# A change to a kernel

A Trainium2 kernel in raw Bass. Each change is traced through the code before it is run; then its result is given, and at the end why.

## The inputs

From the reference program:

~~~python
D_MODEL = 1024
BATCH = 1
SEQ = 256
DEPTH = 1
GDN_HEADS = 8
GDN_DK = 128
GDN_DV = 128
GDN_CONV = 4
GDN_CHUNK = 64
NSA_HEADS = 8
NSA_GROUPS = 2
NSA_DH = 128
CMP_BLOCK = 32
CMP_STRIDE = 16
CMP_HIDDEN = 256
SEL_BLOCK = 64
SEL_TOPN = 16
WINDOW = 512
NSA_Q_BLOCK = 32
FORCE_BONUS = 1000.0
REL_BUCKETS = 32
REL_MAX_DIST = 1024
FFN_HIDDEN = ((8 * D_MODEL + 3 * 256 - 1) // (3 * 256)) * 256
NORM_EPS = 1e-6
GDN_QK_W = GDN_HEADS * GDN_DK
GDN_V_W = GDN_HEADS * GDN_DV
NSA_W = NSA_HEADS * NSA_DH
NSA_KV_W = NSA_GROUPS * NSA_DH
IN_SPLITS = (GDN_QK_W, GDN_QK_W, GDN_V_W, GDN_V_W, GDN_HEADS, GDN_HEADS,
             NSA_W, 6 * NSA_KV_W, 3 * NSA_HEADS, 2 * D_MODEL)
IN_WIDTH = sum(IN_SPLITS)
kernel_name = "hybrid_gdn_nsa_gated_merge_swiglu"
_drawn_inputs = setup_inputs
def setup_inputs(seed: int = 0) -> dict:
    key = jax.random.key(seed)
    ks = jax.random.split(key, 21)
    L = DEPTH
    f32 = jnp.float32
    def nrm(k, shape, scale):
        return jax.random.normal(k, shape, f32) * scale
    dt = jnp.exp(jax.random.uniform(ks[5], (L, GDN_HEADS), f32, math.log(1e-3), math.log(1e-1)))
    return {
        "x": nrm(ks[0], (BATCH, SEQ, D_MODEL), 1.0),
        "norm1_w": 1.0 + nrm(ks[1], (L, D_MODEL), 0.02),
        "w_in": nrm(ks[2], (L, D_MODEL, IN_WIDTH), D_MODEL ** -0.5),
        "conv_w": nrm(ks[3], (L, GDN_CONV, 2 * GDN_QK_W + GDN_V_W), GDN_CONV ** -0.5),
        "a_log": jnp.log(jax.random.uniform(ks[4], (L, GDN_HEADS), f32, 1.0, 16.0)),
        "dt_bias": dt + jnp.log(-jnp.expm1(-dt)),
        "gdn_norm_w": 1.0 + nrm(ks[6], (L, GDN_DV), 0.02),
        "cmp_pe": nrm(ks[7], (L, 2, CMP_BLOCK, NSA_DH), 0.02),
        "cmp_w1": nrm(ks[8], (L, 2, CMP_BLOCK * NSA_DH, CMP_HIDDEN), (CMP_BLOCK * NSA_DH) ** -0.5),
        "cmp_w2": nrm(ks[9], (L, 2, CMP_HIDDEN, NSA_DH), CMP_HIDDEN ** -0.5),
        "q_norm_w": 1.0 + nrm(ks[10], (L, NSA_DH), 0.02),
        "k_norm_w": 1.0 + nrm(ks[11], (L, 3, NSA_DH), 0.02),
        "rel_bias": nrm(ks[12], (REL_BUCKETS, NSA_HEADS), 0.5),
        "w_proj_a": nrm(ks[13], (L, GDN_V_W, D_MODEL), GDN_V_W ** -0.5),
        "w_proj_b": nrm(ks[14], (L, NSA_W, D_MODEL), NSA_W ** -0.5),
        "w_out": nrm(ks[15], (L, D_MODEL, D_MODEL), D_MODEL ** -0.5),
        "norm2_w": 1.0 + nrm(ks[16], (L, D_MODEL), 0.02),
        "w_gate": nrm(ks[17], (L, D_MODEL, FFN_HIDDEN), D_MODEL ** -0.5),
        "w_up": nrm(ks[18], (L, D_MODEL, FFN_HIDDEN), D_MODEL ** -0.5),
        "w_down": nrm(ks[19], (L, FFN_HIDDEN, D_MODEL), FFN_HIDDEN ** -0.5),
    }
def setup_inputs(seed=0):
    import zlib
    import numpy as np
    out = dict(_drawn_inputs(seed))
    spreads = {}
    factors = {'norm1_w': 4.28,
     'gdn_norm_w': 8.0,
     'cmp_pe': 43.521,
     'q_norm_w': 8.0,
     'k_norm_w': 8.0,
     'norm2_w': 13.517,
     'rel_bias': 4.98}
    for name, (base, spread) in spreads.items():
        noise = np.random.default_rng([zlib.crc32(name.encode()), seed]).standard_normal(out[name].shape)
        drawn = base * np.exp(spread * noise) if base else spread * noise
        out[name] = jnp.asarray(drawn.astype(out[name].dtype))
    for name, factor in factors.items():
        out[name] = (out[name] * factor).astype(out[name].dtype)
    return out
~~~

## The kernel

This version passes the check below. Parts that the changes do not touch are left out, as marked.

~~~python
import math
from contextlib import ExitStack
import concourse.bass as bass
import numpy as np
from concourse import mybir
D_MODEL, SEQ = 1024, 256
HEADS, DH = 8, 128
GROUPS = 2
CMP_BLOCK, CMP_STRIDE, CMP_HIDDEN = 32, 16, 256
NCMP = SEQ // CMP_STRIDE - CMP_BLOCK // CMP_STRIDE + 1
CONV = 4
REL_BUCKETS, REL_MAX_DIST = 32, 1024
FFN = ((8 * D_MODEL + 3 * 256 - 1) // (3 * 256)) * 256
EPS = 1e-6
P = 128
# ... lines 16 to 18 left out
LEVELS = int(math.log2(P))
NEG = -1e30
# ... lines 21 to 46 left out
CHUNKS = weight_chunks()
# ... lines 48 to 60 left out
    elif _k not in NO_BANK:
# ... lines 62 to 76 left out
SUB = 16
# ... lines 78 to 80 left out
for _l in range(FIRST_LEVEL, LEVELS):
    STAGES += [f"X{_l}"] + ([f"Y{_l}", f"T{_l}"] if _l < LEVELS - 1 else [f"Z{_l}"])
STAGES += ["w0", "s1", "v1", "o1", "ot"]
NB = 4
GRING = 3
RSQ_A, RSQ_B = 0.703952253, 2.38924456
RSQ_C = 1.0 / (RSQ_A * 3.0 / 8.0) ** 2
def stage_use(name, b):
    return NB * STAGES.index(name) + b
# ... lines 90 to 96 stand in the diff
    where = CHUNKS[n] + (half,) if n < len(CHUNKS) else None
    return [STAGE_AT[where]] if where in STAGE_AT else []
EARLY_SPLIT = {AT["cmpk", 0]: AT["nq", 0], AT["nq", 1]: AT["nq", 2], AT["nq", 3]: AT["ks", 0], AT["kw", 0]: AT["vs", 0],
# ... lines 100 to 118 left out
def slot_misc(n, half):
    return [m for m, where in MISC_SLOTS.items() if where == (n, half)]
MIX_TURNS = {AT["mgb", 2]: 0, AT["wo", 0]: 1}
def slot_units(n, half):
    i = 2 * n + half - FIRST_UNIT
# ... lines 124 to 130 stand in the diff
    with ctx:
        KB = 1024
        base = 16512
# ... lines 134 to 140 left out
        def own(name, shape, dt=f32):
            n = int(np.prod(shape[1:])) * (1 if dt == u8 else 4)
            return at(name, take(n), shape, dt)
# ... lines 144 to 153 left out
        sel4 = at("sel4", yb_at + 8 * KB, [P, 32])
# ... lines 155 to 162 left out
        kT, qT, vT, kn, ET, AXb, ATb, Db, DTb = (ar(i, n) for i, n in enumerate(
# ... lines 164 to 188 left out
        kc = at("kc", z_at + 2 * KB, [NCMP, GROUPS, DH])
# ... lines 190 to 194 left out
        bias_g = own("bias_g", [P, HEADS, SEQ])
# ... lines 196 to 203 left out
        cmp2 = at("cmp2", pt_at + 2 * KB, [P, 2, 2, DH])
# ... lines 205 to 209 left out
        wsm_hi = at("wsm_hi", pt_at, [P, KT, NSMALL], f32r)
        wsm_lo = at("wsm_lo", pt_at + 1280, [P, KT, NSMALL], f32r)
# ... lines 212 to 218 stand in the diff
        ones_sq = ar(8, "ones_sq", (P, P))
        cols_a = ar(8, "cols_a", (P, CONV * 24), off=512)
        levels = own("levels", [P, 2 * LEVELS, P], u8)
        onehot = at("onehot", sc_at + 2560, [REL_BUCKETS + 1, 384])
        relb = own("relb", [REL_BUCKETS + 1, HEADS])
        bias_v = at("bias_v", pt_at + 2560, [HEADS, 384])
        cols_b = own("cols_b", [P, NROWS])
        small = own("small", [P, TT, NSMALL])
        rowvalid = own("rowvalid", [P, 1])
# ... lines 228 to 230 left out
        col = {n: col_all[:, j] for j, n in enumerate(col_names)}
        two = lambda n: col_all[:, col_names.index(n):col_names.index(n) + 2].rearrange("p a h t -> p (a h t)")
        gates = own("gates", [P, TT, 3 * HEADS])
        ksum = own("ksum", [P, 8])
        kr = own("kr", [P, 8])
        wk = own("wk", [P, 3])
        zw = own("zw", [P, 1])
        warm = own("warm", [P, 1])
        scol = {n: own("s_" + n, [P, 8]) for n in ("c", "d", "x", "nm", "se", "fac")}
        xs = own("xs", [P, TT, 3])
        kcT = own("kcT", [P, GROUPS, 32])
# ... lines 242 to 248 stand in the diff
        raw_in = [sem(f"raw_in{i}") for i in range(NRAW + 1)]
        hi_done, lo_done = sem("hi_done"), sem("lo_done")
        first_hi, first_lo, second_lo = sem("first_hi"), sem("first_lo"), sem("second_lo")
# ... lines 252 to 257 stand in the diff
        vec_in, ident_in, const_in, levels_in, small_in, misc_in = sem("vec_in"), sem("ident_in"), sem("const_in"), sem("levels_in"), sem("small_in"), sem("misc_in")
        bias_out, bias_in = sem("bias_out"), sem("bias_in")
        csum_mm, csum_out, csum_tr = sem("csum_mm"), sem("csum_out"), sem("csum_tr")
# ... lines 261 to 263 left out
        pre_pe, pre_dve, pre_act = sem("pre_pe"), sem("pre_dve"), sem("pre_act")
        xss, xn_done = sem("xss"), sem("xn_done")
        tr_ready, h_hi_done, h_lo_done = sem("tr_ready"), sem("h_hi_done"), sem("h_lo_done")
        conv_acc, conv_done, conv_sq = (sem(n) for n in ("conv_acc", "conv_done", "conv_sq"))
        cols_ready, rk_ready, rq_ready, rn_ready = sem("cols_ready"), sem("rk_ready"), sem("rq_ready"), sem("rn_ready")
        g_mm = sem("g_mm")
        g_out = [sem(f"g_out{i}") for i in range(GRING)]
        et_ready, kf_ready, ss_ready, on_ready = (sem(n) for n in (
# ... lines 272 to 276 left out
        stage_cols, flat_zero = sem("stage_cols"), sem("flat_zero")
        fac_ready, vc_zero = sem("fac_ready"), sem("vc_zero")
        cmp2_in, et_scaled = sem("cmp2_in"), sem("et_scaled")
# ... lines 280 to 347 left out
        def wait_use(eng, name, b):
            u = stage_use(name, b)
            eng.wait_ge(g_out[u % GRING], u // GRING + 1)
# ... lines 351 to 357 left out
        def problems(t, b):
            return t[:, 4 * b:4 * b + 4, :]
# ... lines 360 to 364 left out
        def pcol(name, b):
            return col[name][:, 2 * b:2 * b + 2, :].rearrange("p h t -> p (h t)")
        def wide_col(name, b):
            return pcol(name, b).unsqueeze(2).to_broadcast([P, 4, P])
        block = ctx.enter_context(nc.Block())
        @block.sync
        def _(sp):
            for t in range(TT):
                sp.dma_start(x_sb[:, t, :], x[0, t * P:(t + 1) * P, :]).then_inc(x_tile[t], 16)
            sp.dma_start(ident[:], c_ident).then_inc(ident_in, 16)
            def load_chunk(n):
                m = RAW_BEFORE[n]
                if m is None and n in AHEAD:
                    sp.wait_ge(csum_mm, 2)
                if m is not None:
                    if m in SPLIT_NO:
                        sp.wait_ge(hi_done, SPLIT_NO[m] + 1)
                        wait_lo(sp, SPLIT_NO[m])
                    else:
                        sp.wait_ge(half_done, 2 * m + 2)
                for where, src in chunk_source(n):
                    r = raw[RAW_OF[n]]
                    dst = r[:, :, where] if where is not None else r[:].rearrange("p k c -> p (k c)").rearrange("p (k c) -> p k c", k=src.shape[1])
                    sp.dma_start(dst, src).then_inc(raw_in[RAW_OF[n]], 16)
            for k, landed in ((slice(0, KT // 2), raw_first), (slice(KT // 2, KT), raw_in[0])):
                sp.dma_start(raw[0][:, k, :], chunk_source(0)[0][1][:, k, :]).then_inc(landed, 16)
# ... lines 391 to 397 stand in the diff
            sp.dma_start(wsm[:, :, 2 * HEADS:], wi[:, :, NGATE:NGATE + 3 * HEADS]).then_inc(small_in, 16)
            for n in range(3, len(CHUNKS)):
                load_chunk(n)
            for i in range(4):
                sp.wait_ge(fin, i + 1)
                t, c = i // 2, i % 2
                sp.dma_start(out[0].rearrange("(t p) d -> p t d", p=P)[:, t, c * 512:(c + 1) * 512],
                             out_sb[:, t, c * 512:(c + 1) * 512]).then_inc(out_done, 16)
            sp.wait_ge(out_done, 64)
        @block.gpsimd
        def _(pool):
            nc.gpsimd.memset(ones[:], 1.0).then_inc(ones_set, 1)
            nc.gpsimd.memset(ones_sq[:], 1.0).then_inc(ones_set, 1)
# ... lines 411 to 415 left out
            pool.dma_start(onehot[:], c_onehot).then_inc(misc_in, 16)
            pool.dma_start(rowvalid[:], c_rowvalid).then_inc(misc_in, 16)
            pool.dma_start(par[:, 0, :], a_log[0:1, :].to_broadcast([P, HEADS])).then_inc(misc_in, 16)
            pool.dma_start(par[:, 1, :], dt_bias[0:1, :].to_broadcast([P, HEADS])).then_inc(misc_in, 16)
            nc.gpsimd.memset(flat[:], 0.0).then_inc(flat_zero, 1)
            pool.wait_ge(hi_done, 1)
            nc.gpsimd.tensor_tensor(w_lo[0][:, KT // 2:, :], raw[0][:, KT // 2:, :], w_hi[0][:, KT // 2:, :].bitcast(f32),
                                    ALU.subtract).then_inc(second_lo, 1)
            for k in range(8):
                pool.wait_ge(conv_done, k + 1)
                if k == 4:
                    pool.wait_ge(csum_mm, 1)
# ... lines 428 to 453 stand in the diff
                nc.gpsimd.tensor_tensor(problems(kn, b), problems(kn, b), wide_col("kf", b), ALU.mult).then_inc(kf_ready, 1)
            rows = lambda t, s: t[s * SUB:(s + 1) * SUB, :, s * SUB:(s + 1) * SUB]
            cells = lambda d, s: bass.AP(d.tensor, s * 16 * SUB * SUB, [[SUB, SUB], [SUB * SUB, 16], [1, SUB]])
            for b in range(NB):
                wait_use(pool, "gram", b)
            for s in range(NSUB):
# ... lines 460 to 465 stand in the diff
            pool.wait_ge(solved, 1)
            pool.dma_start(sub_d, sub_t[:]).then_inc(sub_back, 16)
            pool.wait_ge(solved, 2)
            pool.dma_start(sub_dt, sub_tt[:]).then_inc(sub_back, 16)
            pool.wait_ge(sub_back, 32)
            pool.wait_ge(d_init, 2)
            for s in range(NSUB):
                pool.dma_start(rows(Db, s), cells(sub_d, s)).then_inc(diag_in, 16)
                pool.dma_start(rows(DTb, s), cells(sub_dt, s)).then_inc(diag_in, 16)
            pool.wait_ge(m_out, TURN_KW + 1)
            nc.gpsimd.memset(vcz[:], 0.0).then_inc(vc_zero, 1)
            def scale_o(b):
                pool.wait_ge(of_ready, 1)
                nc.gpsimd.tensor_tensor(problems(kT, b), problems(kT, b), wide_col("of", b), ALU.mult).then_inc(o_scaled, 1)
                pool.wait_ge(o_scaled, b + 1)
                pool.wait_ge(zs_done, 2 if b < NB // 2 else 4)
# ... lines 482 to 487 left out
        def _(act):
            count = [0]
            def link(ins):
                count[0] += 1
                ins.then_inc(act_step, 1)
                act.wait_ge(act_step, count[0])
# ... lines 494 to 513 left out
            nc.scalar.activation(xn_sb[:, 1, 512:], x_sb[:, 1, 512:], ACT.Copy, scale=scol["x"][:, 5:6]).then_inc(xn_done, 1)
            act.wait_ge(raw_first, 16)
            nc.scalar.activation(w_hi[0][:, 0:KT // 2, :], raw[0][:, 0:KT // 2, :], ACT.Copy).then_inc(first_hi, 1)
            for k in range(KT):
# ... lines 518 to 521 left out
                if k == 0:
                    act.wait_ge(pre_dve, 2)
                nc.scalar.activation(h_hi[:, k, :], ps[2 + k // 2][:, (k % 2) * SEQ:(k % 2 + 1) * SEQ], ACT.Copy,
                                     scale=cols_b[:, ROW_N1 + k:ROW_N1 + k + 1]).then_inc(h_hi_done, 1)
# ... lines 526 to 531 left out
            def small_gates():
                act.wait_ge(cols_ready, 1)
                link(nc.scalar.activation(col["t0"][:], col["t0"][:], ACT.Exp))
                act.wait_ge(misc_in, 80)
                nc.scalar.activation(par[:, 0, :], par[:, 0, :], ACT.Exp)
                nc.scalar.activation(col["t0"][:], col["t0"][:], ACT.Ln, bias=ones[:, 0:1]).then_inc(pre_act, 1)
            def decay_factors():
                act.wait_ge(cols_ready, 2)
                nc.scalar.activation(col["eg"][:], col["gc"][:], ACT.Exp)
# ... lines 541 to 546 stand in the diff
                    for half, (part, copied_one) in enumerate(((gsum, gside), (usum, uside))):
                        act.wait_ge(half_done, 2 * n + 1 + half)
                        if i >= 2:
# ... lines 550 to 566 left out
                if kind in ("gk", "gq", "gv"):
                    k = {"gk": 0, "gq": 4, "gv": 8}[kind] + i
                    if k >= 2:
                        act.wait_ge(conv_done, k - 1)
                    else:
                        act.wait_ge(pre_dve, 1)
# ... lines 573 to 575 left out
                    for a in range(2):
# ... lines 577 to 579 left out
                        ins = nc.scalar.activation(cacc[k % 2][:, a, :], part, ACT.Copy, scale=tap(k, a, CONV - 1))
# ... lines 581 to 597 left out
            def evacuate_wide(n, t):
                kind, i = CHUNKS[n]
                j = i - 1 + t
                if kind == "gz":
# ... lines 602 to 608 left out
                    nc.scalar.activation(gates_t[t][:].rearrange("p a c -> p (a c)"), stream_ps[(BANK_USE[n] + t) % 2][:],
                                         ACT.Tanh, scale=0.5).then_inc(zt, 1)
                if kind in ("mga", "mgb"):
# ... lines 612 to 616 left out
                    nc.scalar.activation(gates_t[t][:].rearrange("p a c -> p (a c)"), stream_ps[(BANK_USE[n] + t) % 2][:],
                                         ACT.Tanh, scale=0.5).then_inc(mg_done, 1)
            def split_mix(c):
                for b in (2 * c, 2 * c + 1):
                    act.wait_ge(mix_turned, b + 1)
                    nc.scalar.activation(mix_hi[:, 2 * b:2 * b + 2, :].rearrange("p k c -> p (k c)"), ps[2 + b][:], ACT.Copy, scale=0.5).then_inc(mix_hi_done, 1)
            def evacuate_late(n):
                kind, i = CHUNKS[n]
                if kind == "wo" and i >= 1:
# ... lines 626 to 630 left out
                    for t in range(TT):
                        act.wait_ge(x1_done, t + 1 if i == 1 else i + 1)
                        c = slice(0, 2 * CW) if i == 1 else slice(i * CW, (i + 1) * CW)
# ... lines 634 to 637 left out
                        act.wait_ge(half_done, 2 * AT["dn", (i - 4) // 2] + 1 + i % 2)
                    nc.scalar.activation(g_hi[i % 4][:], gu[i % 2][:], ACT.Copy).then_inc(g_hi_done, 1)
            def conv_step(k):
# ... lines 641 to 655 stand in the diff
                        nc.scalar.activation(problems(dst, b)[:, :, c], b4[:, :, c], ACT.Copy).then_inc(done, 1)
                    elif name == "w0":
                        act.wait_ge(g_mm, u + 1)
                        link(nc.scalar.activation(problems(AXb, b)[:, 0:4:2, :], b4[:, 0:2, :], ACT.Copy))
                        nc.scalar.activation(problems(Db, b)[:, 1:4:2, :], b4[:, 2:4, :], ACT.Copy, scale=-1.0).then_inc(done, 1)
                    elif name == "v1":
                        act.wait_ge(g_mm, u + 1)
                        link(nc.scalar.activation(problems(AXb, b)[:, 1:4:2, :], b4[:, 0:2, :], ACT.Copy))
                        for hh in range(2):
                            h = 2 * b + hh
                            ins = nc.scalar.activation(problems(Db, b)[:, 2 * hh + 1, :], b4[:, 2 + hh, :], ACT.Copy,
                                                       scale=col["gl"][:, h, 1:2])
                            if hh == 0:
                                link(ins)
                            else:
                                ins.then_inc(done, 1)
                    elif name == "o1":
                        act.wait_ge(done, u // GRING + 1)
                        nc.scalar.activation(problems(kn, b), problems(kT, b), ACT.Square).then_inc(ss_ready, 1)
            def misc(m):
                if m in (TURN_KS, TURN_KW):
# ... lines 677 to 679 left out
                    nc.scalar.activation(dst, log_ps[:].rearrange("p (t g c) -> p t g c", t=TT, g=GROUPS), ACT.Copy,
                                         scale=wk[:, 1 + j:2 + j]).then_inc(m_out, 1)
# ... lines 682 to 686 left out
                elif m == W2_V:
                    act.wait_ge(m_pe, m + 1)
                    act.wait_ge(vc_zero, 1)
                    for c in range(4):
                        rows = slice(32 * c, 32 * c + NCMP)
                        ins = nc.scalar.activation(vcz[rows, c, :], pv_ps[rows, DH:2 * DH], ACT.Copy)
# ... lines 693 to 705 left out
            def unit(i):
                if i < len(UNITS):
# ... lines 708 to 710 left out
                    for a in range(2):
                        nc.scalar.activation(sc[i % 3][:, a, 0:w], sc[i % 3][:, a, 0:w], ACT.Exp,
                                             bias=scol["nm"][:, 2 * (i % 3) + a:2 * (i % 3) + a + 1],
# ... lines 714 to 727 left out
            def second_norm(i):
                act.wait_ge(tr_ready, 4 + i + 1)
                for k in (2 * i, 2 * i + 1):
                    nc.scalar.activation(h_hi[:, k, :], ps[2 + k // 2][:, (k % 2) * SEQ:(k % 2 + 1) * SEQ], ACT.Copy,
                                         scale=cols_b[:, ROW_N2 + k:ROW_N2 + k + 1]).then_inc(h_hi_done, 1)
            for n in range(len(CHUNKS) + 1):
                kind, i = CHUNKS[n] if n < len(CHUNKS) else (None, 0)
                first_half_out = n < len(CHUNKS) and is_wide(n) and i % 2
                if n == 0:
                    act.wait_ge(raw_in[1], 16)
                    for k, done in ((slice(0, KT // 2), early_hi), (slice(KT // 2, KT), hi_done)):
                        nc.scalar.activation(w_hi[1][:, k, :], raw[1][:, k, :], ACT.Copy).then_inc(done, 1)
                else:
# ... lines 741 to 749 left out
                        evacuate(n - 1)
                    elif n in GU_OPENING:
# ... lines 752 to 759 stand in the diff
                    small_out()
                if n == 4:
                    small_gates()
# ... lines 763 to 770 stand in the diff
                    if half == 1 and n in MIX_TURNS:
                        split_mix(MIX_TURNS[n])
# ... lines 773 to 775 left out
                    if n - 1 in (AT["cmpk", 3], AT["cmpv", 3]) and half == 0:
# ... lines 777 to 780 left out
                    if (n, half) == (AT["ks", 0], 1):
                        act.wait_ge(csum_mm, 3)
# ... lines 783 to 787 left out
                    if (n, half) == SOFTMAX_C:
                        act.wait_ge(pc_s, 1)
                        nc.scalar.activation(pc[:], pc[:], ACT.Exp).then_inc(pc_e, 1)
                    for b in SPLIT_YA.get((n, half), []):
                        u = stage_use("ot", b)
                        act.wait_ge(g_mm, u + 1)
                        nc.scalar.activation(ya_hi[:, 2 * b:2 * b + 2, :].rearrange("p k c -> p (k c)"), gdn_ps[u % GRING][:], ACT.Copy,
                                             scale=zw[:]).then_inc(ya_hi_done, 1)
# ... lines 796 to 807 left out
        def _(dve):
            count = [0]
            def link(ins):
                count[0] += 1
                ins.then_inc(dve_step, 1)
                dve.wait_ge(dve_step, count[0])
# ... lines 814 to 861 left out
            nc.vector.tensor_tensor(w_lo[0][:, 0:KT // 2, :], raw[0][:, 0:KT // 2, :], w_hi[0][:, 0:KT // 2, :].bitcast(f32),
                                    ALU.subtract).then_inc(first_lo, 1)
            dve.wait_ge(pre_dve, 2)
            h_low(0, ROW_N1)
            dve.wait_ge(pre_pe, 3)
            nc.vector.tensor_copy(bias_v[:], ps[1][0:HEADS, 0:384]).then_inc(pre_dve, 1)
            for k, split, done in ((slice(0, KT // 2), early_hi, early_lo), (slice(KT // 2, KT), None, lo_done)):
# ... lines 869 to 872 left out
                nc.vector.tensor_tensor(w_lo[1][:, k, :], raw[1][:, k, :], w_hi[1][:, k, :].bitcast(f32), ALU.subtract).then_inc(done, 1)
# ... lines 874 to 876 left out
            def small_split():
                dve.wait_ge(pre_act, 1)
                nc.vector.tensor_tensor(wsm_lo[:], wsm[:], wsm_hi[:].bitcast(f32), ALU.subtract).then_inc(pre_dve, 1)
            def small_columns():
# ... lines 881 to 884 left out
                link(nc.vector.tensor_tensor(col["t1"][:], a, par[:, 1, :].unsqueeze(2).to_broadcast([P, HEADS, TT]), ALU.add))
                link(nc.vector.tensor_scalar(col["t2"][:], col["t1"][:], -1.0, None, ALU.mult))
                nc.vector.tensor_tensor(col["t0"][:], col["t1"][:], col["t2"][:], ALU.min).then_inc(cols_ready, 1)
                link(nc.vector.tensor_scalar(col["t1"][:], col["t1"][:], 0.0, None, ALU.max))
            def small_gates():
                dve.wait_ge(pre_act, 2)
                link(nc.vector.tensor_tensor(col["t1"][:], col["t1"][:], col["t0"][:], ALU.add))
# ... lines 892 to 897 stand in the diff
            def stage_columns():
                dve.wait_ge(pre_act, 3)
                link(nc.vector.tensor_scalar(col["beta"][:], col["beta"][:], 0.5, 0.5, ALU.mult, ALU.add))
                nc.vector.tensor_tensor(col["gl"][:, :, 1], col["eg"][:, :, 1], col["rq"][:, :, 1], ALU.mult).then_inc(stage_cols, 1)
                nc.vector.scalar_tensor_tensor(col["nbeta"][:], col["beta"][:], -1.0, col["rk"][:], ALU.mult, ALU.mult).then_inc(stage_cols, 1)
                nc.vector.tensor_tensor(col["kf"][:, :, 1], col["beta"][:, :, 1], col["eg"][:, :, 1], ALU.mult).then_inc(stage_cols, 1)
                link(nc.vector.tensor_scalar(gates[:], gates[:], 0.5, 0.5, ALU.mult, ALU.add))
            def conv(k):
                dve.wait_ge(copied, k + 1)
                step = [0, 0]
                for j in range(CONV - 1):
                    for a in range(2):
# ... lines 910 to 912 left out
                        ins = nc.vector.scalar_tensor_tensor(acc, src[:, a, j:j + SEQ], tap(k, a, j), acc, ALU.mult, ALU.add)
                        if (j, a) == (CONV - 2, 1):
                            ins.then_inc(conv_acc, 1)
                        else:
                            count[0] += 1
                            step[a] = count[0]
                            ins.then_inc(dve_step, 1)
            def of_heads(bank):
                return bank[:].rearrange("p (a t c x) -> p a t c x", a=2, t=TT, c=4)[:, :, :, :, 0]
            def by_chunk(name):
                return col[name][:].rearrange("p (c a) t -> p a t c", a=2)
            def gdn(name):
                for b in range(NB):
# ... lines 926 to 942 stand in the diff
                        nc.vector.tensor_tensor(problems(vT, b), b4, wide_col("beta", b), ALU.mult).then_inc(done, 1)
                    elif name == "gram":
                        dve.wait_ge(et_scaled, b + 1)
                        nc.vector.tensor_tensor(problems(ATb, b), b4, problems(ET, b), ALU.mult).then_inc(done, 1)
                    elif name == "kq":
                        nc.vector.tensor_tensor(problems(ET, b), b4, problems(ET, b), ALU.mult).then_inc(done, 1)
                    elif name[0] in "YZ":
# ... lines 950 to 954 left out
                        nc.vector.copy_predicated(problems(Db if name[0] == "Y" else DTb, b)[:, :, c], m, b4[:, :, c]).then_inc(done, 1)
                    elif name == "s1":
                        link(nc.vector.tensor_copy(problems(Db, b)[:, 0:4:2, :], b4[:, 0:2, :]))
                        nc.vector.tensor_tensor(problems(kT, b)[:, 0:4:2, :], b4[:, 2:4, :],
                                                pcol("rq", b)[:, 0:4:2].unsqueeze(2).to_broadcast([P, 2, P]), ALU.mult).then_inc(done, 1)
                    elif name == "o1":
                        for hh in range(2):
                            q = 2 * hh + 1
                            ins = nc.vector.scalar_tensor_tensor(problems(kT, b)[:, q, :], b4[:, hh, :], pcol("rq", b)[:, q:q + 1],
                                                                 problems(Db, b)[:, q, :], ALU.mult, ALU.add)
                        ins.then_inc(done, 1)
            def output_sums():
                for b in range(NB):
                    dve.wait_ge(ss_ready, b + 1)
                    ins = nc.vector.tensor_reduce(pcol("ss", b), problems(kn, b), AX.X, ALU.add)
# ... lines 970 to 974 left out
            def solve_diagonal(part):
# ... lines 976 to 987 left out
                for n in (4, 8)[part:part + 1]:
                    firsts = range(0, SUB, 2 * n)
                    low = lambda f: f * down + n * SUB
                    for left in (sub_m, sub_t):
                        for j, f in enumerate(firsts):
# ... lines 993 to 995 left out
                            ins = nc.vector.tensor_tensor(view(sub_x, j * n ** 3, (n * n, n), (n, n), (1, n)), view(left, lo, (r, n), (0, n), (c, n)),
                                                          view(sub_t, ro, (0, n), (1, n), (SUB, n)), ALU.mult)
                        link(ins)
                        for j, f in enumerate(firsts):
                            ins = nc.vector.tensor_reduce(view(sub_t, low(f), (SUB, n), (1, n)), view(sub_x, j * n ** 3, (n * n, n), (n, n), (1, n)),
# ... lines 1001 to 1053 left out
            def softmax_c():
# ... lines 1055 to 1061 left out
                    for t in range(TT):
                        ins = nc.vector.tensor_tensor(by_t[:, t], by_t[:, t], g0[:, t, :, :, 0], ALU.mult)
# ... lines 1064 to 1150 left out
            def evacuate_late(n):
                kind, i = CHUNKS[n]
                if kind == "gu":
                    dve.wait_ge(g_hi_done, i + 1)
                    nc.vector.tensor_tensor(g_lo[i % 4][:], gu[i % 2][:], g_hi[i % 4][:].bitcast(f32), ALU.subtract).then_inc(g_lo_done, 1)
            for n in range(len(CHUNKS) + 1):
                kind, _ = CHUNKS[n] if n < len(CHUNKS) else (None, 0)
                if n > 0:
# ... lines 1159 to 1176 left out
                    if n == AT["gu", 0]:
                        dve.wait_ge(xss, TT + 3 * TT)
                        link(nc.vector.tensor_reduce(scol["x"][:, 0:2], xs[:], AX.X, ALU.add))
                        link(radicand(scol["x"][:, 2:4], scol["x"][:, 0:2], 1.0 / D_MODEL, EPS))
                        rsqrt(scol["x"][:, 4:6], scol["x"][:, 2:4], scol["x"][:, 6:8], x1_rstd)
                    if CHUNKS[n - 1] not in LAST_OF_KIND:
                        evacuate_late(n - 1)
# ... lines 1184 to 1190 stand in the diff
                    small_split()
                if n == 4:
                    small_gates()
                if n == 6:
                    decay_factors()
                if n == 7:
                    dve.wait_ge(csum_tr, 1)
                    radicand(by_chunk("t1"), of_heads(ps[6]), 1.0, EPS).then_inc(rk_ready, 1)
                if n == 11:
                    dve.wait_ge(csum_tr, 2)
                    dve.wait_ge(rk_ready, 1)
                    link(radicand(by_chunk("t2"), of_heads(ps[6]), 1.0, EPS, DH ** -0.5))
                    rsqrt(two("rk"), two("t1"), two("rn"), rq_ready)
                    dve.wait_ge(rq_ready, 1)
                for half in range(2):
                    if half == 1 and n < len(CHUNKS) and is_wide(n) and CHUNKS[n][1] % 2:
                        evacuate_wide(n, 0)
                    if half == 1 and n in MIX_TURNS:
# ... lines 1209 to 1214 stand in the diff
                    for name in slot_stages(n, half):
                        gdn(name)
                    if (n, half) in SOLVES:
                        solve_diagonal(SOLVES[n, half])
                    if half == 1 and n - 1 in (AT["cmpk", 3], AT["cmpv", 3]):
                        hidden(0 if n - 1 == AT["cmpk", 3] else 1)
# ... lines 1221 to 1237 left out
                    for b in SPLIT_YA.get((n, half), []):
                        dve.wait_ge(ya_hi_done, b + 1)
                        nc.vector.scalar_tensor_tensor(ya_lo[:, 2 * b:2 * b + 2, :].rearrange("p k c -> p (k c)"), gdn_ps[stage_use("ot", b) % GRING][:], zw[:],
                                                       ya_hi[:, 2 * b:2 * b + 2, :].rearrange("p k c -> p (k c)").bitcast(f32),
                                                       ALU.mult, ALU.subtract).then_inc(ya_lo_done, 1)
# ... lines 1243 to 1261 left out
        def _(pe):
# ... lines 1263 to 1281 left out
            pe.wait_ge(ident_in, 16)
# ... lines 1283 to 1286 left out
            pe.matmul(ps[1][0:HEADS, 0:384], relb[:], onehot[:], start=True, stop=True).then_inc(pre_pe, 1)
# ... lines 1288 to 1290 left out
            def small_columns():
                pe.wait_ge(pre_act, 1)
                pe.wait_ge(pre_dve, 4)
                for k in range(KT):
                    last = three(((wsm_hi, wsm_lo), (h_hi, h_lo)), ps[7][0:NSMALL, 0:SEQ],
# ... lines 1296 to 1307 stand in the diff
                if n in SPLIT_NO:
                    s = SPLIT_NO[n]
# ... lines 1310 to 1388 left out
                else:
# ... lines 1390 to 1412 left out
                    if n == 1 and half == 0:
                        for k in range(KT):
                            if k == 0:
                                pe.wait_ge(pre_dve, 3)
# ... lines 1417 to 1429 left out
                                         k == 0, k == KT - 1)
                return last
# ... lines 1432 to 1437 stand in the diff
                        pe.wait_ge(conv_sq, 4 * (j + 1))
                    pe.wait_ge(ones_set, 2)
                    if j >= 1:
                        pe.wait_ge(csum_out, j)
                    squares, one = (nsq, ones_nq[:]) if j == 2 else (csq, ones_sq[:, 0:32])
                    for i in range(4):
                        last = pe.matmul(ps[5][32 * i:32 * i + 32, :], one, squares[i][:].rearrange("p a c -> p (a c)"), start=True, stop=True)
                    last.then_inc(csum_mm, 1)
                else:
                    pe.wait_ge(csum_out, j + 1)
                    if j == 1:
                        pe.wait_ge(rk_ready, 1)
# ... lines 1450 to 1456 stand in the diff
                        pe.wait_ge(g_out[u % GRING], u // GRING)
# ... lines 1458 to 1470 stand in the diff
                    elif name == "knT" or name[0] == "T":
                        if name[0] == "T":
                            src, before = Db, f"Y{name[1:]}"
                        else:
                            src, before = AXb, "kt"
# ... lines 1476 to 1478 left out
                    elif name in ("gram", "kq"):
                        wait_use(pe, "knT", b)
# ... lines 1481 to 1491 left out
                    elif name[0] in "YZ":
                        l = int(name[1:])
                        wait_use(pe, f"X{l}", b)
# ... lines 1495 to 1612 left out
            for n in range(len(CHUNKS)):
                kind, _ = CHUNKS[n]
                for half in range(2):
# ... lines 1616 to 1653 left out
                    for b in TURN_O.get((n, half), []):
                        turn_o(b)
def shape_constants():
# ... lines 1657 to 1663 stand in the diff
        m = (i[:, None] // (2 * s) == i[None, :] // (2 * s)) & (i[:, None] // s % 2 == 1) & (i[None, :] // s % 2 == 0)
        levels[:, l, :] = m
        levels[:, LEVELS + l, :] = m.T
    dist = SEQ - 1 - np.arange(384)
    d = np.maximum(dist, 0)
    exact = REL_BUCKETS // 2
    large = exact + (np.log(np.maximum(d, 1).astype(np.float32) / np.float32(exact)) / np.float32(math.log(REL_MAX_DIST / exact))
                     * np.float32(REL_BUCKETS - exact)).astype(np.int32)
    bucket = np.where(d < exact, d, np.minimum(large, REL_BUCKETS - 1))
    onehot = np.zeros((REL_BUCKETS + 1, 384), np.float32)
# ... lines 1674 to 1680 stand in the diff
    import concourse.bacc as bacc
    from concourse.bass_utils import run_bass_kernel_spmd
    nc = bacc.Bacc("TRN2", target_bir_lowering=False, num_devices=1)
    arrays = {n: np.ascontiguousarray(inputs[n]) for n in INS}
    arrays.update(shape_constants())
    args = [nc.dram_tensor("in_" + n, a.shape, mybir.dt.from_np(a.dtype), kind="ExternalInput").ap() for n, a in arrays.items()]
    scratch = nc.dram_tensor("bias_rows", [HEADS, 32, 384], mybir.dt.float32, kind="Internal").ap()
# ... lines 1688 to 1692 left out
~~~

## The check

Each version is built for the chip and then run in the instruction-level simulator with its race detector on. The run must end, and the outputs must be finite and agree with the reference within bounds. A version can fail by a data race, a semaphore race, a deadlock, NaN or inf, wrong values, a read of memory that it has not written, or a refusal by the build. The simulator fills memory that was never written with NaN and refuses most reads of bytes that still belong to an earlier tile. The race detector takes semaphore waits and drains, with what follows from them, as order. Queue order serves between TensorE's matmuls and transposes, except in the row-tile case below; on another engine it does not order a compute instruction's write after an earlier compute instruction's read, whatever the distance. It also counts as data races, when nothing orders them, two engines on one PSUM bank and 32-partition quadrant, reads included; two matmuls from different row tiles of one tiling mode into one bank and quadrant; and two Pool instructions in which different Q7 cores both read or both write the same 16 partitions, the cores being counted from each operand's start partition. A wait on an engine's compute instruction covers its earlier compute instructions. Most reads of SBUF or PSUM bytes last written under another tensor's name are refused, padding included.

## Change 1, to the kernel above

~~~diff
--- before.py
+++ after.py
@@ -90,7 +90,7 @@
 FIRST_STAGE_SLOT = AT["gv", 3] + 1
 UNITS = [(h, t) for h in range(HEADS) for t in range(TT)]
 FIRST_UNIT = 2 * AT["gz", 2] + 1
-STAGE_AT = {("kc", 0, 1): "row", ("vc", 0, 0): "kt", ("vc", 0, 1): "vt", ("cmpk", 0, 0): "knT", ("cmpk", 0, 1): "gram", ("cmpk", 1, 1): "kq",
+STAGE_AT = {("gv", 2, 1): "row", ("vc", 0, 0): "kt", ("vc", 0, 1): "vt", ("cmpk", 0, 0): "knT", ("cmpk", 0, 1): "gram", ("cmpk", 1, 1): "kq",
             ("cmpv", 0, 0): "X4", ("vs", 0, 0): "Y4", ("vs", 0, 1): "T4", ("cmpv", 1, 0): "X5", ("vw", 0, 0): "Y5", ("vw", 0, 1): "T5",
             ("cmpv", 2, 0): "X6", ("gz", 0, 0): "Z6", ("gz", 0, 1): "w0", ("cmpv", 3, 0): "s1", ("gz", 1, 0): "v1", ("gz", 1, 1): "o1"}
 def slot_stages(n, half):
@@ -124,7 +124,7 @@
     return [i] if 0 <= i < len(UNITS) + 3 else []
 def hybrid_block(nc, x, norm1_w, w_in, conv_w, a_log, dt_bias, gdn_norm_w, cmp_pe, cmp_w1, cmp_w2,
                  q_norm_w, k_norm_w, rel_bias, w_proj_a, w_proj_b, w_out, norm2_w, w_gate, w_up, w_down,
-                 c_ident, c_upper, c_negmask, c_levels, c_onehot, c_rowvalid, bias_rows, sub_a, sub_d, sub_dt, out):
+                 c_ident, c_upper, c_levels, c_onehot, c_rowvalid, bias_rows, sub_a, sub_d, sub_dt, out):
     f32, f32r, i32, u8 = mybir.dt.float32, mybir.dt.float32r, mybir.dt.int32, mybir.dt.uint8
     ALU, ACT, AX = mybir.AluOpType, mybir.ActivationFunctionType, mybir.AxisListType
     ctx = ExitStack()
@@ -212,7 +212,7 @@
         gate_t = own("gate_t", [P, 2, SEQ])
         gates_t = [gate_t, ar(2, "gate_u", (P, 2, SEQ), off=4 * KB)]
         csum_n = at("csum_n", cursor[0] - 2 * KB, [P, 2 * SEQ])
-        ident, upper, negmask = own("ident", [P, P]), own("upper", [P, P]), own("negmask", [P, P])
+        ident, upper, gc_rows = own("ident", [P, P]), own("upper", [P, P]), own("gc_rows", [P, P])
         vcz = at("vcz", yb_at + 12 * KB, [P, 4, DH])
         ones = own("ones", [P, 4])
         small_ch = ar(3, "small_ch", (NSMALL, SEQ))
@@ -242,7 +242,7 @@
         ps = [ctx.enter_context(nc.psum_tensor(f"ps{i}", [P, 512], f32)) for i in range(8)]
         stream_ps = ps[0:2]
         first_ps = [ps[0][:, 0:SEQ], ps[6][:, 0:SEQ]]
-        gdn_ps = ps[2:5]
+        gdn_ps, row_ps = ps[2:5], ps[2:6]
         log_ps, pt_ps, pv_ps = ps[5], ps[6], ps[7]
         def sem(name):
             return ctx.enter_context(nc.semaphore(name))
@@ -252,6 +252,7 @@
         early_hi, early_lo, cols_set = sem("early_hi"), sem("early_lo"), sem("cols_set")
         raw_first = sem("raw_first")
         rstd_ready = sem("rstd_ready")
+        rows_cum, sel_done, et_masked = sem("rows_cum"), sem("sel_done"), sem("et_masked")
         half_done = sem("half_done")
         copied = sem("copied")
         x_tile = [sem(f"x_tile{t}") for t in range(TT)]
@@ -391,7 +392,6 @@
             sp.wait_ge(vec_in, 112)
             load_chunk(1)
             sp.dma_start(upper[:], c_upper).then_inc(const_in, 16)
-            sp.dma_start(negmask[:], c_negmask).then_inc(const_in, 16)
             load_chunk(2)
             wi = w_in[0].rearrange("(k p) n -> p k n", p=P)
             sp.dma_start(wsm[:, :, 0:2 * HEADS], wi[:, :, GA:GA + 2 * HEADS]).then_inc(small_in, 16)
@@ -428,26 +428,22 @@
                 src = (kT if k < 4 else qT)[:, 4 * (k % 4):4 * (k % 4) + 4, :]
                 nc.gpsimd.tensor_tensor(csq[k % 4][:].rearrange("p a (t c) -> p (a t) c", t=TT), src, src, ALU.mult).then_inc(conv_sq, 1)
             pool.dma_start(levels[:], c_levels).then_inc(levels_in, 16)
-            pool.wait_ge(conv_done, 12)
-            pool.wait_ge(csum_mm, 2)
-            pool.wait_ge(ident_in, 16)
-            pool.wait_ge(pre_dve, 3)
-            pool.dma_start(bias_rows, bias_v[:].unsqueeze(1).to_broadcast([HEADS, 32, 384])).then_inc(bias_out, 16)
-            pool.wait_ge(stage_cols, 3)
+            pool.wait_ge(conv_acc, 12)
             for b in range(NB):
                 pool.wait_ge(et_ready, b + 1)
-                nc.gpsimd.tensor_tensor(problems(ET, b), problems(ET, b), wide_col("rk", b), ALU.mult).then_inc(et_scaled, 1)
+                nc.gpsimd.tensor_tensor(problems(ET, b), problems(ET, b), upper[:].unsqueeze(1).to_broadcast([P, 4, P]), ALU.mult).then_inc(et_masked, 1)
             pool.wait_ge(flat_zero, 1)
             pool.wait_ge(copied, COPY_NO[AT["kc", 0]] + 1)
             for r in range(2):
                 for g in range(GROUPS):
                     dst, src, e = window(0, r, g)
                     nc.gpsimd.tensor_tensor(dst, src, e, ALU.add).then_inc(flat_done, 1)
-            pool.wait_ge(bias_out, 16)
-            for a in range(4):
-                pool.dma_start(bias_g[32 * a:32 * a + 32, :, :],
-                               bass.AP(bias_rows.tensor, P - 1 - 32 * a, [[383, 32], [384 * 32, HEADS], [1, SEQ]])).then_inc(bias_in, 16)
-            pool.dma_start(cmp2[:], cmp_w2[0].rearrange("c (k p) d -> p c k d", p=P)).then_inc(cmp2_in, 16)
+            pool.wait_ge(stage_cols, 3)
+            for b in range(NB):
+                pool.wait_ge(et_masked, b + 1)
+                nc.gpsimd.tensor_tensor(problems(ET, b), problems(ET, b), wide_col("rk", b), ALU.mult).then_inc(et_scaled, 1)
+            pool.wait_ge(pre_dve, 3)
+            pool.dma_start(bias_rows, bias_v[:].unsqueeze(1).to_broadcast([HEADS, 32, 384])).then_inc(bias_out, 16)
             nc.gpsimd.memset(DTb[:], 0.0).then_inc(d_init, 1)
             for b in range(NB):
                 wait_use(pool, "kt", b)
@@ -460,6 +456,11 @@
                 pool.dma_start(cells(sub_a, s), rows(ATb, s)).then_inc(sub_out, 16)
             pool.wait_ge(sub_out, 16 * NSUB)
             pool.dma_start(sub_m[:], sub_a).then_inc(sub_in, 16)
+            pool.wait_ge(bias_out, 16)
+            for a in range(4):
+                pool.dma_start(bias_g[32 * a:32 * a + 32, :, :],
+                               bass.AP(bias_rows.tensor, P - 1 - 32 * a, [[383, 32], [384 * 32, HEADS], [1, SEQ]])).then_inc(bias_in, 16)
+            pool.dma_start(cmp2[:], cmp_w2[0].rearrange("c (k p) d -> p c k d", p=P)).then_inc(cmp2_in, 16)
             pool.wait_ge(hi_done, SPLIT_NO[AHEAD[-1]] + 1)
             wait_lo(pool, SPLIT_NO[AHEAD[-1]])
             nc.gpsimd.memset(Db[:], 0.0).then_inc(d_init, 1)
@@ -541,6 +542,10 @@
                 nc.scalar.activation(col["kf"][:], col["gl"][:], ACT.Exp)
                 nc.scalar.activation(col["beta"][:], small[:, :, HEADS:2 * HEADS].rearrange("p t h -> p h t"), ACT.Tanh, scale=0.5)
                 nc.scalar.activation(gates[:], small[:, :, 2 * HEADS:], ACT.Tanh, scale=0.5).then_inc(pre_act, 1)
+            def decays():
+                for b in range(NB):
+                    wait_use(act, "row", b)
+                    nc.scalar.activation(problems(ET, b), problems(ET, b), ACT.Exp, scale=-1.0).then_inc(et_ready, 1)
             def evacuate(n, steps="ab"):
                 kind, i = CHUNKS[n]
                 if kind == "gu" and "a" in steps:
@@ -641,15 +646,21 @@
                     act.wait_ge(conv_acc, k + 1)
                     dst = (kT, qT, vT)[k // 4][:, 4 * (k % 4):4 * (k % 4) + 4, :]
                     nc.scalar.activation(dst, cacc[k % 2][:].rearrange("p a (t c) -> p (a t) c", t=TT), ACT.Silu).then_inc(conv_done, 1)
+            def row_differences(b):
+                u = stage_use("row", b)
+                act.wait_ge(g_mm, u + 1)
+                rows4 = row_ps[b][:].rearrange("p (q c) -> p q c", q=4)
+                for q in range(4):
+                    ins = nc.scalar.activation(problems(ET, b)[:, q, :], rows4[:, q, :], ACT.Relu, scale=-1.0, bias=pcol("gc", b)[:, q:q + 1])
+                ins.then_inc(g_out[u % GRING], 1)
             def gdn(name):
+                if name == "row":
+                    return
                 for b in range(NB):
                     u = stage_use(name, b)
                     bank, done = gdn_ps[u % GRING], g_out[u % GRING]
                     b4 = bank[:].rearrange("p (q c) -> p q c", q=4)
-                    if name == "row":
-                        act.wait_ge(done, u // GRING + 1)
-                        nc.scalar.activation(problems(ET, b), problems(ET, b), ACT.Exp).then_inc(et_ready, 1)
-                    elif name == "knT" or name[0] in "XT":
+                    if name == "knT" or name[0] in "XT":
                         dst = {"k": ATb, "X": AXb, "T": DTb}[name[0]]
                         act.wait_ge(g_mm, u + 1)
                         c = level_columns(name)
@@ -752,8 +763,14 @@
                         evacuate(n - 1, "b")
                     if CHUNKS[n - 1] not in LAST_OF_KIND:
                         evacuate_late(n - 1)
-                for k in {FIRST_STAGE_SLOT: [n - 2, n - 1]}.get(n, [n - 2] if 2 <= n < FIRST_STAGE_SLOT else []):
-                    conv_step(k)
+                if 2 <= n <= FIRST_STAGE_SLOT:
+                    conv_step(n - 2)
+                for b in {FIRST_STAGE_SLOT - 1: (0, 1), FIRST_STAGE_SLOT: (2, 3)}.get(n, ()):
+                    row_differences(b)
+                if n == FIRST_STAGE_SLOT:
+                    decay_factors()
+                    decays()
+                    conv_step(n - 1)
                 if n == 2:
                     small_split()
                 if n == 3:
@@ -763,8 +780,6 @@
                 if n in (6, 10):
                     act.wait_ge(csum_mm, 1 if n == 6 else 2)
                     nc.scalar.activation(csum[:], ps[5][:], ACT.Copy).then_inc(csum_out, 1)
-                if n == FIRST_STAGE_SLOT:
-                    decay_factors()
                 for half in range(2):
                     if half == 1 and first_half_out:
                         evacuate_wide(n, 0)
@@ -892,6 +907,8 @@
                 nc.vector.scalar_tensor_tensor(col["g"][:], col["t1"][:], -1.0, par[:, 0, :].unsqueeze(2).to_broadcast([P, HEADS, TT]), ALU.mult, ALU.mult).then_inc(pre_dve, 1)
             def decay_factors():
                 dve.wait_ge(pre_pe, 5)
+                for b in range(NB):
+                    nc.vector.tensor_copy(gc_rows[32 * b:32 * b + 4, :], ps[7][32 * b:32 * b + 4, 0:P]).then_inc(rows_cum, 1)
                 link(nc.vector.tensor_copy(col["gc"][:].rearrange("p h t -> p (h t)"), ps[7][:, 384:400]))
                 nc.vector.tensor_tensor(col["gl"][:].rearrange("p h t -> p (h t)"), ps[7][:, 400:416],
                                         col["gc"][:].rearrange("p h t -> p (h t)"), ALU.subtract).then_inc(cols_ready, 1)
@@ -926,17 +943,10 @@
                     u = stage_use(name, b)
                     bank, done = gdn_ps[u % GRING], g_out[u % GRING]
                     b4 = bank[:].rearrange("p (q c) -> p q c", q=4)
-                    mine = name in ("row", "kt", "vt", "gram", "kq", "s1", "o1", "ot") or name[0] in "YZ"
+                    mine = name in ("kt", "vt", "gram", "kq", "s1", "o1", "ot") or name[0] in "YZ"
                     if mine:
                         dve.wait_ge(g_mm, u + 1)
-                    if name == "row":
-                        for q in range(4):
-                            ins = nc.vector.scalar_tensor_tensor(problems(ET, b)[:, q, :], b4[:, q, :], pcol("gc", b)[:, q:q + 1],
-                                                                 negmask[:], ALU.subtract, ALU.add)
-                        ins.then_inc(done, 1)
-                        if b == NB - 1:
-                            stage_columns()
-                    elif name == "kt":
+                    if name == "kt":
                         nc.vector.tensor_tensor(problems(kn, b), b4, wide_col("rk", b), ALU.mult)
                         nc.vector.tensor_tensor(problems(AXb, b), b4, wide_col("nbeta", b), ALU.mult).then_inc(done, 1)
                     elif name == "vt":
@@ -1184,7 +1194,7 @@
                 if n == 4:
                     small_columns()
                 if n == 5:
-                    link(nc.vector.tensor_reduce(sel4[:], ident[:].rearrange("p (a m) -> p m a", m=32), AX.X, ALU.add))
+                    nc.vector.tensor_reduce(sel4[:], ident[:].rearrange("p (a m) -> p m a", m=32), AX.X, ALU.add).then_inc(sel_done, 1)
                 if 1 <= n < FIRST_STAGE_SLOT:
                     conv(n - 1)
                 if n == 2:
@@ -1209,6 +1219,7 @@
                         split_mix(MIX_TURNS[n])
                     if (n, half) == (FIRST_STAGE_SLOT, 0):
                         conv(n - 1)
+                        stage_columns()
                     if half == 1 and n in LATE_IN_SLOT:
                         for m in slot_splits(n):
                             split_lo(m)
@@ -1296,12 +1307,14 @@
                                  lambda a: a[:, k, :], lambda a: a[:, k, :], k == 0, k == KT - 1)
                 last.then_inc(pre_pe, 1)
             def decay_columns():
-                pe.wait_ge(const_in, 32)
+                pe.wait_ge(const_in, 16)
                 pe.wait_ge(pre_dve, 5)
                 pe.wait_ge(ones_set, 2)
                 for t in range(TT):
                     pe.matmul(ps[7][:, 384 + t:400:2], upper[:], col["g"][:, :, t], start=True, stop=True)
-                    last = pe.matmul(ps[7][:, 400 + t:416:2], ones_sq[:], col["g"][:, :, t], start=True, stop=True)
+                    pe.matmul(ps[7][:, 400 + t:416:2], ones_sq[:], col["g"][:, :, t], start=True, stop=True)
+                for b in range(NB):
+                    last = pe.matmul(ps[7][32 * b:32 * b + 4, 0:P], pcol("g", b), upper[:], start=True, stop=True)
                 last.then_inc(pre_pe, 1)
             def half_chunk(n, half):
                 kind, i = CHUNKS[n]
@@ -1432,6 +1445,7 @@
             def head_sums(j, half):
                 if half == 0:
                     if j == 2:
+                        wait_use(pe, "row", NB - 1)
                         pe.wait_ge(nq_sq, 4)
                         pe.wait_ge(ones_set, 4)
                     else:
@@ -1450,7 +1464,20 @@
                     for i in range(4):
                         last = transpose((ps[7] if j == 2 else ps[6])[:, i * P:(i + 1) * P], (csum_n if j == 2 else csum)[:, i * P:(i + 1) * P])
                     last.then_inc(csum_tr, 1)
+            def decay_rows():
+                pe.wait_ge(rows_cum, NB)
+                pe.wait_ge(sel_done, 1)
+                for q in range(4):
+                    for b in range(NB):
+                        group = slice(32 * b, 32 * b + 4)
+                        last = pe.matmul(row_ps[b][:, q * P:(q + 1) * P], sel4[group, q:q + 1].to_broadcast([4, P]), gc_rows[group, :],
+                                         start=True, stop=True)
+                        if q == 3:
+                            last.then_inc(g_mm, 1)
             def gdn(name):
+                if name == "row":
+                    decay_rows()
+                    return
                 for b in range(NB):
                     u = stage_use(name, b)
                     if u >= GRING:
@@ -1458,13 +1485,7 @@
                     b4 = gdn_ps[u % GRING][:].rearrange("p (q c) -> p q c", q=4)
                     p4 = lambda t: problems(t, b)
                     mm = lambda q, lhsT, rhs, start=True, stop=True: pe.matmul(b4[:, q, :], lhsT, rhs, start=start, stop=stop)
-                    if name == "row":
-                        pe.wait_ge(pre_dve, 5)
-                        if b == 0:
-                            pe.wait_ge(rk_ready, 1)
-                        for q in range(4):
-                            last = mm(q, pcol("g", b)[:, q:q + 1].to_broadcast([P, P]), upper[:])
-                    elif name in ("kt", "vt"):
+                    if name in ("kt", "vt"):
                         pe.wait_ge(conv_done, b + 1 + (8 if name == "vt" else 0))
                         for q in range(4):
                             last = transpose(b4[:, q, :], p4(kT if name == "kt" else vT)[:, q, :])
@@ -1657,7 +1678,6 @@
     i = np.arange(P)
     ident = np.eye(P, dtype=np.float32)
     upper = (i[:, None] <= i[None, :]).astype(np.float32)
-    negmask = np.where(i[:, None] <= i[None, :], 0.0, NEG).astype(np.float32)
     levels = np.zeros((P, 2 * LEVELS, P), np.float32)
     for l in range(LEVELS):
         s = 1 << l
@@ -1674,7 +1694,7 @@
     onehot[bucket, np.arange(384)] = 1.0
     onehot[REL_BUCKETS, dist < 0] = NEG
     rowvalid = (i >= CMP_BLOCK - 1).astype(np.float32)[:, None]
-    return {"c_ident": ident, "c_upper": upper, "c_negmask": negmask, "c_levels": levels, "c_onehot": onehot, "c_rowvalid": rowvalid}
+    return {"c_ident": ident, "c_upper": upper, "c_levels": levels, "c_onehot": onehot, "c_rowvalid": rowvalid}
 INS = ["x", "norm1_w", "w_in", "conv_w", "a_log", "dt_bias", "gdn_norm_w", "cmp_pe", "cmp_w1", "cmp_w2", "q_norm_w", "k_norm_w",
        "rel_bias", "w_proj_a", "w_proj_b", "w_out", "norm2_w", "w_gate", "w_up", "w_down"]
 def kernel(**inputs):
~~~

### Trace

1. Hunks in order.
- `STAGE_AT`: "row" moves from ("kc",0,1) to ("gv",2,1).
- Signature, `shape_constants`, its return and the sync load lose `c_negmask`. `negmask` gives its [P,P] space to `gc_rows`.
- `row_ps = ps[2:6]`; semaphores `rows_cum`, `sel_done`, `et_masked` are new.
- Pool: four waits go, `conv_acc` 12 comes, ET is multiplied by `upper`, the `rk` product waits `et_masked`, and the bias and `cmp2` DMAs move later.
- ACT: `decays`, `row_differences`; `decay_factors` and the last `conv_step` are reordered.
- DVE: four copies ps[7] -> `gc_rows`; the "row" branch goes; `sel4` signals `sel_done`; `stage_columns` follows `conv(11)`.
- PE: `const_in` 16, four matmuls into ps[7], `decay_rows`, and a wait in `head_sums(2)`.

2. Arguments. The dict order is now ident, upper, levels, onehot, rowvalid, and the signature has the same order. `NEG` remains for `onehot`. One const DMA remains, and PE waits 16, which it can reach. `gc_rows` is exactly negmask's 64 KiB, 512 bytes per partition, so space is unchanged.

3. `decay_columns`. For b=0, lhsT `pcol("g",0)` is [128,4] and rhs `upper` is [128,128], with output ps[7][0:4,0:128]; for b=3 the output is at partitions 96:100. Output starts at 0/32/64/96 are legal column tiles. K is 128 throughout, so there is one row tile. Row j holds sum_k g[k,j]·upper[k,c], the cumulative sum, in (h t) order. Does `start=True` harm columns 384:416? By the Trainium skill's PSUM page the flag clears bits and not data, and those columns take no later accumulation, so they survive. Earlier contents of ps[7] (small columns) were consumed on the way to `pre_dve` 5, which PE waits.

4. DVE copies. `dve.wait_ge(pre_pe, 5)` now meets the last of the four matmuls, hence all matmuls before it. Every copy reads and writes partitions 32b:32b+4, four words high, fp32. `rows_cum` reaches 4. The read of ps[7] is closed before `cols_ready` 2.

5. `sel4`. Sum over a of ident[p, 32a+m] gives 1 where p mod 32 = m. `sel4[32b+r, q]` is 1 only for r=q, so `decay_rows` gives row q of `gc_rows` on every output partition. PE waits `rows_cum` 4 and `sel_done` 1, so both operands are written, under those names. Only the four written rows of each group are read; unwritten `gc_rows` rows stay out of it.

6. Row tiles. b=0 uses row tile 0 into ps[2], b=1 row tile 32 into ps[3], b=2 row tile 64 into ps[4], b=3 row tile 96 into ps[5]. Each bank gets a single row tile, all four q alike. `g_mm` rises at q=3 for b=0,1,2,3: values 1 to 4. PE completes matmuls in program order, so `g_mm >= u+1` means bank b is complete, u being 0..3 if "row" opens `STAGES` (the opening line is left out; `if u >= GRING` and the old use of u without a prior wait fit it).

7. ps[5] is also the csum bank. Could `decay_rows` b=3 write it while ACT copies csum(1)? ACT copies at n=10 after `csum_mm` 2 and raises `csum_out` to 2. `decay_rows` runs at slot gv2 half 1; with gk, gq, gv taking slots 0..11 that is slot 10. `head_sums(1, half 1)` waits `csum_out` 2. Timing fits n in (6,10): squares need `conv_done` 8, made by ACT at n=9, and DVE waits `csum_tr` 2 at n=11. The PE call order within (10,1) stands in left-out lines 1616 to 1653. The printed lines show neither order; nothing in them places the row stage before the transposes' wait. This stays the open place.

8. After the rows, `head_sums(2,0)` writes ps[5]. `wait_use(pe,"row",3)`: u=3, so `g_out[0] >= 2`. ACT's increments for b=0 and b=3 are the first two on `g_out[0]`; the next comes from kt b=2 (u=6), whose PE work itself waits `g_out[0] >= 2`. No other increment can meet the wait. kt u=4 uses ps[3] with `g_out[1] >= 1` (row b=1), u=5 uses ps[4] with `g_out[2] >= 1` (row b=2), u=6 uses ps[2] with `g_out[0] >= 2`, later than row b=0. The changed bank of b=3 costs nothing.

9. `row_differences` reads `pcol("gc", b)` as bias. Does the `g_mm` wait cover it? `rows_cum` is raised before DVE writes `gc`, so that chain alone does not. But ACT at n=11 first runs `conv_step(9)`, whose `act.wait_ge(conv_acc, k + 1)` needs 10. DVE's `conv(9)` is issued at n=10, while `decay_factors` and its linked `gc` copy are at n=6. A wait on a DVE instruction covers its earlier ones, so `gc` is ordered before the read at n=11 and n=12. Closed by `conv_acc`.

10. Values. Before: exp(gc[c]-gc[p]+mask). Now: Relu(-gc[c]+gc[p]), then exp(-that). For p<=c the difference is non-negative since g is non-positive, so the same exponential results; for p>c Relu gives 0, exp gives 1 and `upper` makes it 0. No inf appears. On the diagonal both sums differ by rounding only. Relu, scale immediate and [P,1] bias are legal on ACT, and Relu is in every table set (the ScalarE page of the Trainium skill).

11. ACT in place. `decays` waits `g_out` of its own `row_differences`: 0≥1, 1≥1, 2≥1, 0≥2. Pool multiplies after `et_ready` b+1; `upper` landed before through PE's `const_in` wait and the chain to `et_ready`. The second product waits `et_masked` b+1, and `rk` is older than `stage_cols` 3. DVE gram still waits `et_scaled`.

12. Pool's removed waits. The DTb memset overwrites `ones_sq` and `cols_a` if DTb is arena 8, as the tuple order suggests. Taps are last read by DVE `conv(11)`: `pool.wait_ge(conv_acc, 12)` covers that, and ACT's tap reads precede it. `ones_sq` in head sums: `et_ready` comes from ACT after its `csum_mm` 2 wait at n=10. `decay_columns` is older. The Silu of `conv_step(11)` writes vT, which Pool does not touch here; moreover Pool waits `copied` of kc0, apparently raised by ACT's `evacuate` a slot later.

13. Does ET at n=11 meet an older tenant? csq's last readers are bounded by `csum_mm` 2 on ACT at n=10. cacc cannot have shared with ET on printed ordering, since old DVE rows were not ordered after Silu(11). Other tenants of arena 4 are left out.

14. `bias_v` (pt+2560..4096) overlaps `cmp2` (pt+2048..4096). The cmp2 load still follows `bias_out` 16. Its consumers wait on `cmp2_in` and `bias_in`, in uses after the gram stage as far as printed.

15. Progress. DVE at n=12 does `conv(11)`, needing `copied` 12 from ACT `evacuate(11)`, which precedes ACT's row waits. `stage_columns` needs `pre_act` 3, from ACT `decay_factors` needing `cols_ready` 2 (n=6) and rows from PE slot 10. ACT then needs `conv_acc` 12, raised before `stage_columns`. No cycle. `nbeta` is covered for kt by the later link on gates, whose wait covers earlier DVE work.

16. Weighing. No certain fault stands. The riskiest access is `decay_rows` b=3 into ps[5]: its later side closes at `wait_use(pe, "row", NB - 1)`, its earlier side rests on `pe.wait_ge(csum_out, j + 1)` in half 1 of the same slot, with the call order unseen. The next is `gc` on ACT, closed by `act.wait_ge(conv_acc, k + 1)`. A pass is forecast, with a data race on ps[5] as the main alternative.

Verdict before the run: it passes the check (chance of passing: 75 in 100).

### Result

The version passed the check.

## Why change 1 passed

A near version failed with a data race:

~~~text
RaceCondition: Single-core race (core 0)
WRITE(cmp2_136) without proper synchronization with prior op READ(bias_v_158) that updates bias_out to 16, but this WRITE only waited on bias_out >= 0. Both are SDMA packets (numbered per (queue, engine) ring, over the whole run, in the order their producers registered them): prior is packets on SWDGE queue 0 (qPoolDynamic) engines 0,1,2,3,4,5,6,7 (#6 on engine 0); current is packets on SWDGE queue 0 (qPoolDynamic) engines 0,1,2,3,4,5,6,7,8,9,10,11,12,13,14,15 (#7 on engine 0): the two DMAs spray these bytes over their engines differently (or the simulator does not know which engine moves whic [cut]
[cut]
~~~

From that version to this one:

~~~diff
--- before.py
+++ after.py
@@ -445,6 +445,8 @@
             pool.wait_ge(pre_dve, 3)
             pool.dma_start(bias_rows, bias_v[:].unsqueeze(1).to_broadcast([HEADS, 32, 384])).then_inc(bias_out, 16)
-            pool.dma_start(cmp2[:], cmp_w2[0].rearrange("c (k p) d -> p c k d", p=P)).then_inc(cmp2_in, 16)
             nc.gpsimd.memset(DTb[:], 0.0).then_inc(d_init, 1)
+            for b in range(NB):
+                wait_use(pool, "kt", b)
+                nc.gpsimd.tensor_tensor(problems(kn, b), problems(kn, b), wide_col("kf", b), ALU.mult).then_inc(kf_ready, 1)
             rows = lambda t, s: t[s * SUB:(s + 1) * SUB, :, s * SUB:(s + 1) * SUB]
             cells = lambda d, s: bass.AP(d.tensor, s * 16 * SUB * SUB, [[SUB, SUB], [SUB * SUB, 16], [1, SUB]])
@@ -453,7 +455,4 @@
             for s in range(NSUB):
                 pool.dma_start(cells(sub_a, s), rows(ATb, s)).then_inc(sub_out, 16)
-            for b in range(NB):
-                wait_use(pool, "kt", b)
-                nc.gpsimd.tensor_tensor(problems(kn, b), problems(kn, b), wide_col("kf", b), ALU.mult).then_inc(kf_ready, 1)
             pool.wait_ge(sub_out, 16 * NSUB)
             pool.dma_start(sub_m[:], sub_a).then_inc(sub_in, 16)
@@ -462,4 +461,5 @@
                 pool.dma_start(bias_g[32 * a:32 * a + 32, :, :],
                                bass.AP(bias_rows.tensor, P - 1 - 32 * a, [[383, 32], [384 * 32, HEADS], [1, SEQ]])).then_inc(bias_in, 16)
+            pool.dma_start(cmp2[:], cmp_w2[0].rearrange("c (k p) d -> p c k d", p=P)).then_inc(cmp2_in, 16)
             pool.wait_ge(hi_done, SPLIT_NO[AHEAD[-1]] + 1)
             wait_lo(pool, SPLIT_NO[AHEAD[-1]])
~~~

The easiest break is the shared space of `bias_v` and `cmp2`. `cmp2` starts at `pt_at + 2 * KB` and holds 2048 bytes per partition, 2048 to 4096. `bias_v` starts at `pt_at + 2560` and holds 384 × 4 = 1536 bytes, 2560 to 4096, on 8 partitions. The `bias_rows` DMA reads `bias_v`, and the `cmp2` load overwrites all of it.

In this version `pool.wait_ge(bias_out, 16)` stands before the `bias_g` loads and the `cmp2` load, so the read has completed before the write is issued. The near version issued the `cmp2` load directly after the `bias_rows` DMA. Its message names that pair: `WRITE(cmp2_136)` against `READ(bias_v_158)`, with only `bias_out >= 0` waited. The earlier DMA is on engines 0 to 7 and the later on 0 to 15.

The message shows that one issuing queue gave no order here. The DMA page of the Trainium skill agrees: nothing orders DMAs across the engines, so the issuer must wait for the full count. A chip could store `cmp2` bytes as bias; not run.

For the new row stage, `wait_use(pe, "row", NB - 1)` guards ps[5] before the next head sums, and ACT's `act.wait_ge(conv_acc, k + 1)` in `conv_step(9)` covers the earlier `gc` copy.

The trace in hindsight. The forecast was right. Step 14 decided the near version's hazard: it found the overlap of `bias_v` and `cmp2` and closed it with `bias_out` 16, though step 16 ranked ps[5] and `gc` above it. Step 1 is false at "four waits go": only `conv_done` 12, `csum_mm` 2 and `ident_in` 16 leave; `pre_dve` 3 comes back ahead of the moved `bias_rows` DMA, while `stage_cols` 3 and `bias_out` 16 also move. Step 15 is false at "which precedes ACT's row waits": at n=11 `row_differences` for b=0 and 1 comes before `evacuate(11)` at n=12, and only b=2 and 3 come after it; there is still no cycle, since those two wait on PE's slot 10 rows, which do not need `evacuate(11)`. Steps 6 and 8 rest on the unprinted head of `STAGES`, step 7 on the unprinted PE call order, and steps 12 and 13 partly on guesses about slots and tenants. The pass settles the doubts on ps[5] and on ET's older tenants for the simulator only.

To carry over. When a DMA load moves in a Pool program, compute whether its destination overlaps the source of an earlier DMA, and check that a wait for that DMA's full semaphore count still stands before the load; issuing both from the same queue orders the later write after the earlier read only within one DMA engine's ring, not across the engines over which their packets may be spread.
